# A change to a kernel

A Trainium2 kernel in raw Bass. Each change is traced through the code before it is run; then its result is given, and at the end why.

## The inputs

From the reference program:

~~~python
D_MODEL = 1024
BATCH = 1
SEQ = 256
DEPTH = 2
PLE_DIM = 256
MLA_HEADS = 8
MLA_NOPE = 64
MLA_ROPE = 32
MLA_V = 64
MLA_QK = MLA_NOPE + MLA_ROPE
MLA_Q_LORA = 384
MLA_KV_LORA = 128
ROPE_THETA = 10000.0
Q_BLOCK = 128
FNET_GROUPS = 4
GQA_Q_HEADS = 8
GQA_KV_HEADS = 2
GQA_GROUP = GQA_Q_HEADS // GQA_KV_HEADS
GQA_HEAD_DIM = 64
WINDOW = 128
WIN_BLOCK = 128
FFN_DIM = -(-8 * D_MODEL // (3 * 256)) * 256
RMS_EPS = 1e-6
IN_SPLITS = (MLA_Q_LORA, MLA_KV_LORA, MLA_ROPE,
             GQA_Q_HEADS * GQA_HEAD_DIM, GQA_KV_HEADS * GQA_HEAD_DIM, GQA_KV_HEADS * GQA_HEAD_DIM,
             D_MODEL, D_MODEL, D_MODEL)
IN_COLS = sum(IN_SPLITS)
N_HEADS = 16
HEAD_DIM = 64
ATTN_DIM = N_HEADS * HEAD_DIM
ROT_DIM = HEAD_DIM // 4
ROPE_THETA_2 = 500000.0
D_FF = 2816
FFN_RESIDUAL_WEIGHT = 0.5
N_A_LAYERS = DEPTH // 2
N_B_LAYERS = DEPTH - N_A_LAYERS
DILATION_PAIRS = ((128, 1), (512, 4), (2048, 16))
MOBA_BLOCK = 256
MOBA_TOPK = 3
MOBA_Q_CHUNK = 32
def setup_inputs(seed=0):
    out = dict(first_inputs(seed))
    for name, value in second_inputs(seed + 1).items():
        if name != "x":
            out[name + "_2"] = value
    return out
def setup_inputs(seed=0):
    import zlib
    import numpy as np
    out = dict(_drawn_inputs(seed))
    spreads = {}
    factors = {'mla_q_norm': 3.635,
     'gqa_sink': 5.743,
     'ffn1_norm_2': 8.0,
     'mix_norm_2': 8.0,
     'ffn2_norm_2': 8.0,
     'kv_norm_2': 8.0,
     'final_norm_2': 2.727}
    for name, (base, spread) in spreads.items():
        noise = np.random.default_rng([zlib.crc32(name.encode()), seed]).standard_normal(out[name].shape)
        drawn = base * np.exp(spread * noise) if base else spread * noise
        out[name] = __import__('jax').numpy.asarray(drawn.astype(out[name].dtype))
    for name, factor in factors.items():
        out[name] = (out[name] * factor).astype(out[name].dtype)
    return out
~~~

## The kernel

This version passes the check below. Parts that the changes do not touch are left out, as marked.

~~~python
import math
from collections import namedtuple
from contextlib import ExitStack
import numpy as np
import concourse.bass as bass
from concourse import mybir
P = 128
S = 256
T = S // P
D = 1024
DT = D // P
DEPTH = 2
# ... lines 13 to 15 left out
NOPE, ROPE, VD = 64, 32, 64
# ... lines 17 to 19 left out
G_HD, G_KV = 64, 2
THETA1 = 10000.0
FGROUPS = 4
FW = D // FGROUPS
# ... lines 24 to 31 left out
H2, HD2, ROT = 16, 64, 16
# ... lines 33 to 63 left out
TURNS_FFN = 3 * T
TURN_FFN2 = (("v", 4 + T), ("a", T), ("v", T))
TURN2 = runs(*TURN_FFN2, ("v", 4), ("a", 4), ("v", 4), ("a", 16), *TURN_FFN2, ("v", 4),
             *TURN_FFN2, ("v", 4), ("v", 4), ("a", 4), ("a", 16), *TURN_FFN2)
TURN_HI1 = runs(("1", 6), ("0", 28), ("1", 10), ("0", T), ("1", T), ("1", 4))
HI_FFN2 = (("1", 4 + T), ("0", T), ("1", T))
TURN_HI2 = runs(*HI_FFN2, ("1", 4), ("0", 24), *HI_FFN2, ("1", 4), *HI_FFN2, ("1", 4), ("0", 24), *HI_FFN2)
COLUMNS = NCH - 2
assert len(TURN_HI1) == len(TURN1) and len(TURN_HI2) == len(TURN2)
SCORE1 = runs(("a", H1), ("v", H1))
SCORE2 = runs(("v", 2 * H2))
CLASSES = {
    "half": (HALF1, HALF2),
    "turn": (TURN1, TURN2),
    "score": (SCORE1, SCORE2),
    "gu": ("v" * (2 * NCH), "v" * (2 * NCH * 4)),
    "pair": ("v" * H1, "v" * H2),
# ... lines 81 to 86 stand in the diff
START_WORDS = START_FREQ + ROPE // 2
WARM_SHORT, WARM_LONG, WARM_START = 6, 3, 10
AHEAD_ONE, AHEAD_TWO = 6, 3
BASE = 1
BY_DMA = ("landed", "gain_in", "aux_in")
PER_LAYER = dict(
    landed=32 * UNITS1 // SLOTS, hi=UNITS1, lo=UNITS1,
    half_done=len(HALF1), turn_done=len(TURN1), score_done=2 * H1, gu_done=2 * NCH, pair_done=H1,
    half_hi=3 * FGROUPS, mirror_hi=FGROUPS, mirror_lo=FGROUPS, turn_hi=TURN_HI1.count("1"), pair_hi=H1,
    first_hi=2, mask_abs=1, p_hi=1, p_lo=1, squared=14, inverse=14, gain_in=48, aux_in=32, silu=2 * T + COLUMNS,
    inner_hi=COLUMNS, inner_lo=COLUMNS, times=2 * COLUMNS, low_half=2 * COLUMNS, spread=T,
    h_ready=6, c_ready=2, x_ready=6, e_ready=2, merged=2,
    out_lo=1, seam_lo=1, second_lo=1, eg_part=1, q_ready=2, k_ready=1, kv_late=1, q_products=T, kc_ready=1, shift=2 * H1, expd=H1, probs=2 * H1, alibi=H1,
    v_link=40, g_link=15, trig=1,
)
for _c, (_one, _) in CLASSES.items():
    for _e in SPIN:
# ... lines 104 to 106 left out
def unit_ends():
# ... lines 108 to 133 left out
    def values(hf):
        return [*wide(2, hf), *wide(2, hf + 2)]
    two = ffn(0, 0) + wide(4, 2) + wide(4, 4) + values(6) + wide(4, 10)
    two += ffn(2 * NCH, 12) + wide(4, 14) + ffn(4 * NCH, 16)
    two += wide(4, 18) + values(20) + wide(4, 24) + ffn(6 * NCH, 26)
    return one, two, per_layer
ENDS1, ENDS2, PER_LAYER["used"] = unit_ends()
class Ready:
    def __init__(self, before=None, amid=None, rest=None, seam=False, rows_first=(), in_parts=None, part_there=None):
        self.before = before or (lambda t, kt: None)
        self.amid = amid or (lambda t, kt: None)
        self.rest = rest or (lambda t, kt: None)
# ... lines 146 to 151 left out
class Place:
    def __init__(self):
        self.layer = None
        self.chunk = None
    def at(self, name, n):
        key = {"landed": "landed", "gain_in": "gain_in"}.get(name.rstrip("0123456789"), name)
        per = PER_LAYER[key]
        if self.layer is None:
            v = DEPTH * per + n
        elif n >= 0:
            v = self.layer * per + n
        else:
            assert DEPTH == 2
            v = self.layer * (per + n)
        if self.chunk is not None:
            v = v + self.chunk * PER_CHUNK[key]
        return v if key in BY_DMA else v + BASE
    def read(self, cls, k):
        one, two = CLASSES[cls]
        if self.layer is None and k >= 0:
# ... lines 172 to 176 left out
    def end_of(self, u):
        if self.layer is None and u >= 0:
# ... lines 179 to 187 left out
def two_blocks(nc, A, out):
    ctx = ExitStack()
    with ctx:
# ... lines 191 to 200 left out
        both = sb("act", [P, DT, 2, S], F32R)
        act_hi, act_lo = both[:, :, 0, :], both[:, :, 1, :]
# ... lines 203 to 209 left out
        probT = sb("probT", [P, 2, T, S])
# ... lines 211 to 229 left out
        with block1:
# ... lines 231 to 247 left out
            v1 = b1("v1", [P, T, H1, VD])
# ... lines 249 to 256 left out
        with block2:
# ... lines 258 to 262 left out
            qT2 = b2("qT2", [P, H2 // 2, S])
            kT2 = b2("kT2", [P, H2 // 2, S])
            o2_hi = b2("o2_hi", [P, DT, S], F32R)
            o2_lo = b2("o2_lo", [P, DT, S], F32R)
        ps = ctx.enter_context(nc.psum_tensor("ps", [P, 8, 512], F32))
        hq = h[:, 0:T * H1 * QK].rearrange("p (t h c) -> p t h c", t=T, h=H1)
        ht = h[:, :].rearrange("p (t n) -> p t n", t=T)
        junk = prob[:, :, :, :].rearrange("p a t n -> p (a t n)")
        start_in = junk[:, 0:START_WORDS]
        first_cols = start_in[:, 0:D]
        first_col = start_in[:, START_COL:START_POS]
        posq = start_in[:, START_POS:START_FREQ].bitcast(I32)
        freq = start_in[:, START_FREQ:START_WORDS]
        flat_alibi = alibi[:, :, :, :].rearrange("p a t n -> p (a t n)")
        late_products = 4 * T * (H1 // 2) * (ROPE // 2)
        dist_at = alibi[:, :, :, :].rearrange("p a t n -> p (a t n)")
        ki = dist_at[:, 0:2 * S].bitcast(I32).rearrange("p (a n) -> p a n", a=2)
        kf = probT[:, :, :, :].rearrange("p a t n -> p (a t n)")[:, 0:2 * S].rearrange("p (a n) -> p a n", a=2)
        df = dist_at[:, 2 * S:4 * S].rearrange("p (t n) -> p t n", t=T)
        def fa_place(g):
            return 32 * (FGROUPS - 1 - g)
# ... lines 284 to 293 stand in the diff
                    flat[:, 2 * S:4 * S].rearrange("p (j n) -> p j n", j=CH // P))
        sems = {}
        def sem(name):
            if name not in sems:
                sems[name] = ctx.enter_context(nc.semaphore(name))
            return sems[name]
        counted = [sem(name) for name in PER_LAYER if name not in BY_DMA]
        landed = [sem(f"landed{s}") for s in range(SLOTS)]
        s_in = {n: sem(f"in_{n}") for n in ("start", "turned1", "x0", "x1", "const", "mask", "out", "out_r")}
        s_first = [sem(f"first_in{u}") for u in range(2)]
        s_setup = sem("setup")
        s_setup_g = sem("setup_g")
        s_parts = sem("parts")
        s_ident = sem("ident_ready")
        s_end_left = sem("end_left")
        s_out_half = sem("out_half")
        s_added_half = sem("added_half")
# ... lines 311 to 321 left out
        def unit_words(u):
# ... lines 323 to 327 left out
            return {U_UKV: 1024, U_DFT: 2 * 3 * FCOLS}.get(u, UW)
        @blk.sync
        def _(sp):
# ... lines 331 to 390 left out
            for li in range(DEPTH):
                w.layer = li
# ... lines 393 to 435 left out
            w.layer = None
# ... lines 437 to 480 left out
        def _(pe):
# ... lines 482 to 492 left out
            def turn_hi_there(k):
                flags = TURN_HI2 if w.layer is None else TURN_HI1
# ... lines 495 to 544 left out
            def unit_product(u, t, kt, parts, start, stop, ready=None, by_halves=False):
# ... lines 546 to 553 left out
                ready.before(t, kt)
                return product(parts, start, stop,
                               weights_lo=(lambda: low_weights_there(u, ready)) if t == 0 and ready.seam else None,
                               amid=lambda i: ready.amid(t, kt + i), rows_lo=lambda: ready.rest(t, kt), rows_first=kt in ready.rows_first and t == 0,
                               half=(lambda: unit_hi_there(u)) if t == 0 and by_halves else None,
                               by_turns=w.layer == 0 and t == 0 and by_halves)
# ... lines 560 to 569 left out
            def rows(k, name, n, src=None, ahead=AHEAD_TWO, first_turned=False, rows_first=(), in_parts=None,
# ... lines 571 to 582 left out
                def before(t, kt):
                    if kt == 0:
                        turn_tile(t)
                    if kt % 4 == 0:
                        turn_hi_there(k + 2 * t + kt // 4)
                def amid(t, kt):
                    if kt == ahead:
# ... lines 590 to 592 left out
                def rest(t, kt):
                    if kt % 4 == 0:
                        was_read("turn", k + 2 * t + kt // 4)
# ... lines 596 to 616 left out
            def ffn(u, gu, tn, hf, ready, between=None, by_columns=False):
# ... lines 618 to 640 left out
                def columns(u, gu, first=False):
                    def split_there(buf, half):
                        return buf[:, (u + half) % SLOTS, :].rearrange("p (k g n) -> p k g n", k=4, g=2)
                    def high(half, g):
                        unit_hi_there(u + half)
                        vh = split_there(whi, half)
                        for j in range(CH // P):
# ... lines 648 to 656 left out
                            for k in range(4):
                                nc.tensor.matmul(ps[:, 2 * g + j, :], vh[:, k, g, j * P:(j + 1) * P],
                                                 both[:, 4 * half + k, :, :],
# ... lines 660 to 683 left out
                def down_banks_there():
                    for t in range(T):
                        free_before("half", hf + t)
                        if w.layer is not None:
                            was_read("half", hf - 1)
                def down_by_columns(u, tn):
# ... lines 690 to 692 left out
                    for n, done in ((0, s_end_left), (1, sem("half_done"))):
                        cols = slice(n * 512, (n + 1) * 512)
# ... lines 695 to 745 left out
            def head(i, sc, tn, q, k, v, causal):
                def score_bank():
                    free_before("score", sc)
                    if not causal and i == 4:
                        was_read("turn", TN_K + 2)
                        was_read("turn", TN_K + 3)
                    if not causal and sc == H1:
                        was_read("turn", TN_QC + 1)
                        was_read("turn", TN_KC + 1)
                def score(t):
                    cols = (t + 1) * P if causal else S
                    return nc.tensor.matmul(ps[:, sc % 2, t * S:t * S + cols], q[t], k[:, 0:cols],
                                            start=True, stop=True)
                def turn_probs():
                    if causal:
                        was_read("turn", tn - 1)
                    else:
                        free_before("turn", tn)
                    bank = 2 if causal else 2 + tn % 2
                    pe.wait_ge(sem("probs"), w.at("probs", sc + 1))
                    for kt in range(T):
                        for t in range(kt if causal else 0, T):
                            last = nc.tensor.transpose(ps[:, bank, kt * S + t * P:kt * S + (t + 1) * P],
# ... lines 769 to 784 stand in the diff
                for one in pair:
                    one.score_bank()
                for t in range(T):
                    for one in pair:
                        last = one.score(t)
                        if t == T - 1:
                            last.then_inc(sem("score_done"), 1)
            def outputs(*some):
                for one in some:
                    one.output_bank()
                for even, odd in zip(some[0::2], some[1::2]):
                    for kt in range(T):
                        even.output(kt)
                        last = odd.output(kt)
                    last.then_inc(sem("pair_done"), 1)
            def attend(heads, values, others):
                n = len(heads)
                for s in range(n):
                    if s % 2 and s + 2 < n:
                        scores(heads[s + 1], heads[s + 2])
                    if s == 2:
# ... lines 806 to 813 stand in the diff
                        others[s]()
            def attend_beside(heads, others, singles, beside_first):
                n = len(heads)
                assert len(others) == n
                scores(heads[0])
                others[0]()
                for s in range(n):
                    if s + 1 < singles:
                        scores(heads[s + 1])
                    elif s % 2 and s + 2 < n:
                        scores(heads[s + 1], heads[s + 2])
                    if s in OUTPUTS_AT:
                        outputs(*heads[2 * OUTPUTS_AT[s][0]:2 * OUTPUTS_AT[s][-1] + 2])
                    if s == 0:
                        beside_first()
                    heads[s].turn()
                    if 0 < s < n - 1:
                        others[s + 1]()
# ... lines 832 to 837 left out
            def layer1():
                ready = rows(TN_MIX, "h_ready", 0, ahead=AHEAD_ONE, first_turned=True, second_turned=w.layer == 0,
                             rows_first=(0, 4) if w.layer == 0 else (4,), in_parts=U_Z + 1 if w.layer else None,
                             part_there=seam_half_there)[0]
                def second_there(t, kt):
                    if t == 0 and kt == 2:
# ... lines 844 to 846 left out
                high_first = Ready(amid=second_there if w.layer else None, seam=True, rows_first=(4,),
                                   in_parts=U_Z + 2 if w.layer else None, part_there=second_half_there)
# ... lines 849 to 914 left out
                def over_tokens(g):
# ... lines 916 to 924 left out
                    for t in range(T):
                        for part, c0 in ((0, FCOLS), (1, 2 * FCOLS)):
                            a = fa_place(g) + part * FW
                            parts.append(([bank[:, 0:wide]], fa_hi[:, t, a:a + P], fa_lo[:, t, a:a + P],
                                          [dh[:, t, c0:c0 + wide]], [dl[:, t, c0:c0 + wide]]))
                    last = product(parts, True, True, rows_lo=width_lo_there)
                    if g == FGROUPS - 1:
                        rows_ = slice(fa_place(g) + FW + P, fa_place(0) + FW + P + 1)
                        last = product([([bank[0:fa_place(0) + 1, S:2 * S]], fa_hi[:, t, rows_], fa_lo[:, t, rows_],
# ... lines 934 to 951 left out
                heads = []
                for i in range(H1):
                    heads.append(head(i, i, TN_HEAD + i, halves2(qT[0:QK, i, :]), kT[0:QK, i, :],
                                      v1[:, :, i, :], False))
                for i in range(H1):
                    n, odd = i // (H1 // G_KV), i % 2
                    part = slice(G_HD * odd, G_HD * (odd + 1))
                    heads.append(head(i, H1 + i, TN_HEAD + H1 + i, halves2(qcT[part, i // 2, :]),
                                      kcT[part, 0 if n == odd else 1, :],
# ... lines 961 to 979 left out
                others = [lambda: over_tokens(0)]
                for g in range(1, FGROUPS):
                    others += [lambda g=g: over_width(g), lambda g=g: over_tokens(g)]
                others += [lambda i=i: half_job(i, act_hi, act_lo) for i in range(4)]
# ... lines 984 to 988 left out
                others += [first_branch, *branch[1:]]
                attend_beside(heads, others, H1, beside_first)
                def last_head(t, kt):
                    if (t, kt) == (0, 1):
                        outputs(heads[-2], heads[-1])
                def pairs_read(t, kt):
                    if kt == 0:
                        was_read("pair", H1 - T + t)
# ... lines 997 to 1029 left out
            w.layer = 0
            pe.sem_inc(sem("turn_done"), 2 * T)
            stay_warm(WARM_START, 7)
            for li in range(DEPTH):
                w.layer = li
                layer1()
            w.layer = None
# ... lines 1037 to 1067 left out
            def beside(steps, ready=None):
                first = ready or AT_ONCE
                def amid(t, kt):
                    first.amid(t, kt)
                    if (t, kt) in steps:
                        steps[t, kt]()
                return Ready(first.before, amid, first.rest, first.seam)
            def heads_here(sc):
                nonlocal tn
                heads = []
                for i in range(H2):
                    part = slice(HD2 * (i % 2), HD2 * (i % 2 + 1))
                    heads.append(head(i, sc + i, tn + i, halves2(qT2[part, i // 2, :]), kT2[part, i // 2, :],
                                      v2[:, :, i * HD2:(i + 1) * HD2], True))
                tn += H2
                return heads
# ... lines 1084 to 1100 left out
            def output_block(p, pair, tiles=range(T)):
                unit, k = u + p // 2, p % 2
                if 0 in tiles:
                    was_read("pair", pair + p)
                    if k == 0:
                        unit_there(unit)
                vh, vl = u_view(whi, unit, 2, D), u_view(wlo, unit, 2, D)
                for t in tiles:
                    if p == 0:
                        free_before("half", hf + t)
                    last = product([([ps[:, 4 + 2 * t + n, :] for n in range(2)],
                                     o2_hi[:, p, t * P:(t + 1) * P], o2_lo[:, p, t * P:(t + 1) * P],
                                     [vh[:, k, n * 512:(n + 1) * 512] for n in range(2)],
                                     [vl[:, k, n * 512:(n + 1) * 512] for n in range(2)])], p == 0, p == DT - 1)
                    if p == DT - 1:
                        last.then_inc(sem("half_done"), 1)
                    elif (k, t) == (1, T - 1):
                        last.then_inc(sem("used"), 1)
            def last_block(p, pair, t, n):
                unit, k = u + p // 2, p % 2
                if (t, n) == (0, 0):
                    was_read("pair", pair + p)
                wh, wl = (buf[:, k, n * 512:(n + 1) * 512] for buf in (u_view(whi, unit, 2, D), u_view(wlo, unit, 2, D)))
                return product([([ps[:, 4 + 2 * t + n, :]], o2_hi[:, p, t * P:(t + 1) * P],
                                 o2_lo[:, p, t * P:(t + 1) * P], [wh], [wl])], False, True)
            def mix(heads, pair, hi, lo, steps, nth):
                nonlocal u, hf
                ready, turn_rows = h_rows(AHEAD_ONE)
                for j in range(2):
                    for t in range(T):
                        value_block(0, j, t, hi, lo, steps)
                values, uv, uo, ho = hf, u, u + 4, hf + 2 * T
                def value_late(j, t):
                    nonlocal u, hf
                    u, hf = uv, values
                    value_block(1, j, t, hi, lo)
# ... lines 1137 to 1149 stand in the diff
                pe.wait_ge(s_row_half, nth)
                turn_rows.half(0)
                last_block(last, pair, 1, 1).then_inc(sem("half_done"), 1)
                pe.wait_ge(sem("h_ready"), w.at("h_ready", hr - 1))
                turn_rows.half(1)
                u, hf = uo + 4, ho + T
                return ready
            ready = ffn_here(h_rows(AHEAD_ONE, 1)[0])
            wide_here(act_hi, act_lo, ready)
            turn_q, last_q = head_turner("q_ready", 1, q2)
            wide_here(act_hi, act_lo, beside({(0, 4 + e): lambda e=e: turn_q(e) for e in range(4)}))
            turn_k, last_k = head_turner("k_ready", 1, k2)
            heads = heads_here(0)
            def first_score():
                for k in (last_q - 1, last_q, last_k - 1, last_k):
                    was_read("turn", k)
                scores(heads[0], heads[1])
            def beside_values(turner, tile=0):
                steps = {(0, tile, 1 + e): lambda e=e: turner(e) for e in range(2)}
                steps.update({(1, 0, 2 + e): lambda e=e: turner(2 + e) for e in range(2)})
                steps[1, 1, 3] = first_score
                return steps
            ready = mix(heads, 0, act_hi, act_lo, beside_values(turn_k, 1), 1)
# ... lines 1173 to 1179 left out
            heads = heads_here(H2)
            ready = mix(heads, H2 // 2, o2_hi, o2_lo, beside_values(turn_q), 2)
            ffn_here(ready)
        def stat_of(w, n):
            return n % PER_LAYER["squared"] if w.layer is not None else n
# ... lines 1185 to 1190 left out
        def _(act):
            w = Place()
            done = [0]
            def split(n, halves=False, ended=False):
                for _ in range(n):
                    u = done[0]
                    if w.layer is None and u == len(ENDS2):
# ... lines 1198 to 1205 left out
                    words = unit_words(u) if w.layer is not None else UW
                    in_two = halves or (w.layer is not None and UNITS1 <= u < UNITS1 + 2)
                    half = words // 2 if in_two else 0
                    if in_two:
                        nc.scalar.activation(whi[:, u % SLOTS, 0:half], raw[:, u % SLOTS, 0:half], ACT.Copy)\
# ... lines 1211 to 1213 left out
                    nc.scalar.activation(whi[:, u % SLOTS, half:words], raw[:, u % SLOTS, half:words], ACT.Copy)\
                        .then_inc(sem("hi"), 1)
                    done[0] += 1
            def turned_hi(k, dst, n=4, bank=None):
                act.wait_ge(sem("turn_done"), w.at("turn_done", k + 1))
                bank = 2 + k % 2 if bank is None else bank
                nc.scalar.activation(dst, ps[:, bank, 0:n * P].rearrange("p (j c) -> p j c", j=n),
                                     ACT.Copy).then_inc(sem("turn_hi"), 1)
            def turned_copy(k, dst, n=4, rows=P, bank=None):
                act.wait_ge(sem("turn_done"), w.at("turn_done", k + 1))
                bank = 2 + k % 2 if bank is None else bank
                nc.scalar.activation(dst, ps[0:rows, bank, 0:n * P].rearrange("p (j c) -> p j c", j=n),
                                     ACT.Copy).then_inc(sem("turn_read_a"), 1)
# ... lines 1227 to 1242 left out
            def ffn(gu, tn, norm, between=None):
# ... lines 1244 to 1252 left out
                def columns_hi(n):
                    act.wait_ge(sem("times"), w.at("times", nth * 2 * COLUMNS + n))
                    nc.scalar.activation(hid_hi[:, :, :], hid[:, :, :], ACT.Copy).then_inc(sem("inner_hi"), 1)
                def inner_there(c):
                    act.wait_ge(sem("inner_lo"), w.at("inner_lo", nth * COLUMNS + c))
                def low_half(n, dst, g):
                    act.wait_ge(sem("gu_done"), w.at("gu_done", gu + n))
                    nc.scalar.activation(dst[:, :, :], ps[:, 2 * g:2 * g + 2, S:2 * S], ACT.Copy)\
# ... lines 1261 to 1296 left out
            def exps(i, scale=None, sink_h=None, causal=False):
                _, nm, sm, _, es = soft_of(i)
                if causal:
                    _, name, k = w.read("score", i)
                    act.wait_ge(sem(name), w.at(name, k))
                else:
                    act.wait_ge(sem("shift"), w.at("shift", i + 1))
                if sink_h is not None:
                    nc.scalar.activation(es, nm, ACT.Exp, bias=sink[:, sink_h:sink_h + 1])
                for t in range(T):
                    cols = (t + 1) * P if causal else S
                    src = prob[:, i % PROBS, t, 0:cols] if scale is None else ps[:, i % 2, t * S:t * S + cols]
                    last = nc.scalar.activation(prob[:, i % PROBS, t, 0:cols], src, ACT.Exp, bias=nm[:, t:t + 1],
                                                scale=scale or (-1.0 if causal else 1.0),
                                                accum_out=sm[:, t:t + 1])
                last.then_inc(sem("expd" if scale is None else "score_read_a"), 1)
            def probs_turned(sc, tn, causal):
# ... lines 1314 to 1327 stand in the diff
                square(1, xs[:, 1, :])
            def layer1():
                square_second()
                split(1)
                for t in range(T):
                    act.wait_ge(sem("half_read_v"), w.at("half_read_v", HF_Z + t + 1))
                    square(2 + 2 * t, zs[:, t, 0:Q_LORA])
                    square(3 + 2 * t, zs[:, t, Q_LORA:LORA])
                split(2)
                act.wait_ge(s_setup, ANGLE_STEPS)
                nc.scalar.activation(cs1[:, :, :, :], angles[:, :, :, :], ACT.Sin).then_inc(sem("trig"), 1)
                for t in range(T):
                    turned_hi(TN_C + t, co_hi[:, :, t * P:(t + 1) * P])
                split(2)
                cols = H1 * QK // 2
                for j in range(2):
                    for t in range(T):
# ... lines 1345 to 1347 left out
                        nc.scalar.activation(h[:, t * 2 * cols + j * cols:t * 2 * cols + (j + 1) * cols],
                                             half_bank(HF_UQ + 2 * j + t)[:, 0:cols], ACT.Copy)\
# ... lines 1350 to 1352 left out
                def split_part(c):
# ... lines 1354 to 1358 left out
                    part = slice(c * unit_words(u) // 2, (c + 1) * unit_words(u) // 2)
                    ins = nc.scalar.activation(whi[:, u % SLOTS, part], raw[:, u % SLOTS, part], ACT.Copy)
# ... lines 1361 to 1363 left out
                early = slice(0, H1 // 2)
                for t in range(T):
                    half_there(HF_UKV + t)
                    kv = half_bank(HF_UKV + t, 2).rearrange("p (h c) -> p h c", h=H1)
                    nc.scalar.activation(kfull[:, t, early, 0:NOPE], kv[:, early, 0:NOPE], ACT.Copy)
                    nc.scalar.activation(v1[:, t, early, :], kv[:, early, NOPE:NOPE + VD], ACT.Copy)\
# ... lines 1370 to 1377 left out
                def tokens_hi(g):
# ... lines 1379 to 1381 left out
                    if g == FGROUPS - 1:
                        nc.scalar.activation(four_hi[:, 2 * g + 1, 0:1], bank[:, 0:1], ACT.Copy)
                        nc.scalar.activation(four_hi[:, 2 * g + 1, 1:S], bank[:, S - 1:0:-1], ACT.Copy)\
                            .then_inc(sem("mirror_hi"), 1)
                    else:
                        nc.scalar.activation(four_hi[:, 2 * g + 1, :], bank[:, S:0:-1], ACT.Copy)\
                            .then_inc(sem("mirror_hi"), 1)
                    last = nc.scalar.activation(four_hi[:, 2 * g, :], bank[:, 0:S], ACT.Copy)
                    if g == FGROUPS - 1:
                        act.wait_ge(sem("mirror_hi"), w.at("mirror_hi", FGROUPS))
                        for q in range(FGROUPS):
                            row = fa_place(q)
                            last = nc.scalar.activation(four_hi[0:1, 2 * q + 1, :], bank[row:row + 1, S:2 * S], ACT.Copy)
# ... lines 1395 to 1402 left out
                heads = 2 * H1
                def head_exps(i):
                    if i < H1:
                        exps(i, scale=float(QK) ** -0.5)
                    elif i < heads:
# ... lines 1408 to 1428 left out
                for s in range(heads + 1):
# ... lines 1430 to 1432 left out
                    for pair in OUTPUTS_AT.get(s, ()):
                        pair_hi(pair, (co_hi if pair < H1 // 2 else oc_hi)[:, pair % (H1 // 2), :])
                    if s < heads:
# ... lines 1436 to 1439 left out
                        if 0 < s < heads - 1:
# ... lines 1441 to 1455 left out
                nc.scalar.activation(hid_hi[:, :, :], probT[:, 0, :, :], ACT.Copy).then_inc(sem("p_hi"), 1)
# ... lines 1457 to 1461 left out
                def copy_proj(t):
                    half_there(HF_PROJ + t)
                    src = ps[:, 4 * t:4 * t + 2, :].rearrange("p b n -> p (b n)")
                    nc.scalar.activation(gate[:, t, :], src, ACT.Copy).then_inc(sem("half_read_a"), 1)
# ... lines 1466 to 1508 left out
            w.layer = 0
            def first_hi(t):
                for g, (there, n) in enumerate(((s_turned, t + 1), (sem("h_ready"), w.at("h_ready", t + 1)))):
                    act.wait_ge(there, n)
                    nc.scalar.activation(act_hi[:, 4 * g:4 * g + 4, t * P:(t + 1) * P],
                                         ht[:, t, g * 512:(g + 1) * 512].rearrange("p (j c) -> p j c", j=4),
                                         ACT.Copy).then_inc(sem("turn_hi"), 1)
# ... lines 1516 to 1525 left out
            with act.Fori(0, DEPTH) as li:
                w.layer = li
# ... lines 1528 to 1530 left out
            w.layer = None
# ... lines 1532 to 1573 left out
                                     scale=scale_of(w, norm + t)).then_inc(sem("half_read_a"), 1)
            def turn_queries(between=0):
                nonlocal tn
                for t in range(T):
                    for g in range(2):
                        turned_copy(tn + 2 * t + g, qT2[:, 4 * g:4 * g + 4, t * P:(t + 1) * P])
                    if t == 0:
                        split(between)
                tn += 4
            def attend(sc, norm):
                nonlocal tn, hf
                copy_values(0, 0, norm)
                exps(sc, causal=True)
                copy_values(0, 1, norm)
                split(1)
                for s in range(1, H2 + 2):
                    if s < H2:
# ... lines 1591 to 1598 stand in the diff
                    if s in (2, 8, 12):
                        split(1)
                    if s == H2:
                        split(1, halves=True, ended=True)
                    if s in (3, 4):
                        copy_values(1, s - 3, norm)
                tn += H2
                hf += 2 * T
            tn += 4
            square_second()
            ffn_here(lambda: None)
            next_rows()
            copy_out(q2, sq - T)
            copy_out(k2, sq - T, early=turn_queries)
            tn += 4
            split(1)
            attend(0, sq - T)
# ... lines 1616 to 1629 left out
            attend(H2, shared)
# ... lines 1631 to 1635 left out
            for c in range(2):
                cols = slice(c * 512, (c + 1) * 512)
# ... lines 1638 to 1645 left out
            nc.scalar.activation(ht[:, 1, 512:D], ht[:, 1, 512:D], ACT.Copy, scale=scale_of(w, n))\
# ... lines 1647 to 1650 left out
        def _(dve):
# ... lines 1652 to 1658 left out
            def split(n):
                for _ in range(n):
                    u = done[0]
                    if w.layer is None and u == len(ENDS2):
                        return
                    dve.wait_ge(sem("hi"), w.at("hi", u + 1))
                    words = unit_words(u) if w.layer is not None else UW
# ... lines 1666 to 1683 left out
            def turned_rows_lo(k, t=None, lo=act_lo, hi=act_hi, groups=range(2)):
                for tt in range(T) if t is None else (t,):
                    for g in groups:
                        at = (slice(None), slice(4 * g, 4 * g + 4), slice(tt * P, (tt + 1) * P))
# ... lines 1688 to 1703 left out
            def ffn(gu, tn, norm, share, first=None, then=None):
# ... lines 1705 to 1733 left out
                def turned_part(k, t, lo, hi, bank=None):
                    at = (slice(None), slice(None), slice(t * P, (t + 1) * P))
                    turned_lo(k, lo[at], hi[at], CH // P, bank)
                late_row = w.layer is None and gu == 0
# ... lines 1738 to 1772 left out
            def shifts(i, add=None, scale=1.0, sink_h=None, causal=False):
# ... lines 1774 to 1783 left out
                if sink_h is None:
                    for t in range(T):
                        cols = (t + 1) * P if causal else S
# ... lines 1787 to 1792 left out
                for t in range(T):
                    cols = (t + 1) * P if causal else S
                    last = nc.vector.tensor_tensor_reduce(
                        out=prob[:, i % PROBS, t, 0:cols], in0=ps[:, i % 2, t * S:t * S + cols],
                        in1=add[:, t, 0:cols], scale=scale, scalar=-3e38, op0=ALU.add, op1=ALU.max,
                        accum_out=mx[:, t:t + 1])
                last.then_inc(sem("score_read_v"), 1)
                _, name, n = w.read("score", i)
                dve.wait_ge(sem(name), w.at(name, n))
                nc.vector.tensor_scalar(nm, mx, sink[:, sink_h:sink_h + 1], -1.0, ALU.max, ALU.mult)\
                    .then_inc(sem("shift"), 1)
            def normalise(i, ready, with_sink=False, causal=False):
                _, _, sm, rs, es = soft_of(i)
                dve.wait_ge(sem(ready[0]), w.at(*ready))
                if with_sink:
                    link(nc.vector.tensor_tensor(sm, sm, es, ALU.add))
                link(nc.vector.reciprocal(rs, sm))
                for t in range(T):
                    cols = (t + 1) * P if causal else S
                    last = nc.vector.tensor_scalar(prob[:, i % PROBS, t, 0:cols], prob[:, i % PROBS, t, 0:cols],
                                                   rs[:, t:t + 1], None, ALU.mult)
# ... lines 1814 to 1820 stand in the diff
                _, name, k = w.read("half", hf)
                dve.wait_ge(sem(name), w.at(name, k))
                nc.vector.tensor_tensor(xs[:, t, :], xs[:, t, :], ht[:, t, :], ALU.add)\
                    .then_inc(sem("x_ready"), 1)
            def gained_half(n, g, hf, t, norm):
                dve.wait_ge(sem("squared"), w.at("squared", n + 1))
                dve.wait_ge(sem(f"gain_in{g % 2}"), w.at(f"gain_in{g % 2}", 16 * ((g + 1) // 2)))
                nc.vector.scalar_tensor_tensor(ht[:, t, :], half_bank(hf, 2), scale_of(w, norm), gains[:, g % 2, :],
                                               ALU.mult, ALU.mult).then_inc(sem("half_read_v"), 1)
            def add_inverse(n, hf, t):
                _, name, k = w.read("half", hf)
                dve.wait_ge(sem(name), w.at(name, k))
                inverse_there(n)
                nc.vector.scalar_tensor_tensor(xs[:, t, :], ht[:, t, :], stat[:, stat_of(w, n), 1:2], xs[:, t, :],
                                               ALU.mult, ALU.add).then_inc(sem("x_ready"), 1)
            def norm_x(g, t, ready):
                dve.wait_ge(sem("x_ready"), w.at("x_ready", ready))
                gained(g, ht[:, t, :], xs[:, t, :]).then_inc(sem("h_ready"), 1)
            def layer1():
# ... lines 1840 to 1883 left out
                for t in range(T):
                    at = (slice(None), slice(None), slice(t * P, (t + 1) * P))
# ... lines 1886 to 1901 left out
                def split_part(c):
# ... lines 1903 to 1905 left out
                    part = (slice(None), u % SLOTS, slice(c * half, (c + 1) * half))
# ... lines 1907 to 1947 left out
                late_heads = slice(H1 // 2, H1)
                for t in range(T):
# ... lines 1950 to 1952 left out
                    last = nc.vector.tensor_copy(v1[:, t, late_heads, :], kv[:, late_heads, NOPE:NOPE + VD])
# ... lines 1954 to 1959 left out
                heads = 2 * H1
# ... lines 1961 to 1965 left out
                def head_shifts(i):
                    if i < H1:
                        shifts(i, scale=float(QK) ** -0.5)
                    elif i < heads - 1:
# ... lines 1970 to 1972 left out
                        if i == heads - 2:
# ... lines 1974 to 1984 left out
                    if i < heads:
                        normalise(i, ("score_read_a", i + 1) if i < H1 else ("expd", i - H1 + 1), i >= H1)
                def other(x):
# ... lines 1988 to 1994 left out
                    for c, t in {5: ((0, 0), (0, 1)), 7: ((1, 0),), 8: ((1, 1),)}.get(x, ()):
# ... lines 1996 to 2009 left out
                for s in range(heads + 1):
                    head_shifts(s + 1)
                    for pair in OUTPUTS_AT.get(s, ()):
                        k = pair % (H1 // 2)
                        hi, lo = (co_hi, co_lo) if pair < H1 // 2 else (oc_hi, oc_lo)
                        pair_lo(pair, lo[:, k, :], hi[:, k, :])
                    if s == H1 - 2:
                        split(1)
                    if s + 1 < heads and s + 2 not in behind_shift:
# ... lines 2019 to 2033 left out
                rest(hid_lo[:, :, :], probT[:, 0, :, :], hid_hi[:, :, :]).then_inc(sem("p_lo"), 1)
# ... lines 2035 to 2038 left out
                kept = [(slice(None), (U_OUT + 1) % SLOTS, slice(c * UW // 2, (c + 1) * UW // 2)) for c in range(2)]
# ... lines 2040 to 2104 left out
                kept = [(slice(None), u % SLOTS, slice(c * UW // 2, (c + 1) * UW // 2)) for c in range(2)]
# ... lines 2106 to 2118 left out
                kept = [(slice(None), u % SLOTS, slice(c * UW // 2, (c + 1) * UW // 2)) for c in range(2)]
# ... lines 2120 to 2123 left out
            def turn_of(i):
                return TN_HEAD + i if w.layer is not None else head_turns[i]
            half_hi = 0
            w.layer = 0
# ... lines 2128 to 2142 left out
            def first_lo(u):
                for words, there in ((slice(0, UW // 2), "first_hi"), (slice(UW // 2, UW), "hi")):
# ... lines 2145 to 2165 left out
            with dve.Fori(0, DEPTH) as li:
                w.layer = li
# ... lines 2168 to 2172 left out
            w.layer = None
# ... lines 2174 to 2189 left out
            def first_tile_by_halves(nth):
                for c in range(2):
                    cols = slice(c * 512, (c + 1) * 512)
# ... lines 2193 to 2206 left out
            def split_half(c):
# ... lines 2208 to 2212 left out
                cols = slice(c * UW // 2, (c + 1) * UW // 2)
# ... lines 2214 to 2239 left out
                tn, gu = tn + TURNS_FFN, gu + 2 * NCH
            def turn_keys(between=0):
                nonlocal tn
                for t in range(T):
                    for g in range(2):
                        turned_copy(tn + 2 * t + g, kT2[:, 4 * g:4 * g + 4, t * P:(t + 1) * P])
                split(between)
                tn += 4
            def attend(sc, mask_n):
                nonlocal tn
                dve.wait_ge(s_in["mask"], 16 * mask_n)
                for i in range(H2):
                    head_turns[sc + i] = tn + i
                for s in range(H2 + 3):
                    if s == H2 - 2:
                        shifts(sc + s, add=mask, scale=float(HD2) ** -0.5, causal=True)
                    if 1 <= s <= H2 and s % 2 == 0:
# ... lines 2257 to 2264 stand in the diff
                    if s in (1, 5, 7, 11, 16):
                        split(1)
                    if s > H2:
                        split_half(s - H2 - 1)
                tn += H2
            tn += 4
            ffn_here()
            add_and_norm(0.5)
            split(8)
            hf += 4 * T
            tn += 4
            turn_keys(between=1)
            attend(0, 1)
            add_and_norm()
            ffn_here()
            add_and_norm(0.5, o2_lo, o2_hi)
            for t in range(T):
# ... lines 2282 to 2295 left out
            attend(H2, 2)
# ... lines 2297 to 2300 left out
            for c, there in ((0, s_end_left), (1, None)):
                cols = slice(c * 512, (c + 1) * 512)
# ... lines 2303 to 2316 left out
        def _(pool):
# ... lines 2318 to 2376 left out
            def layer1(li):
# ... lines 2378 to 2382 left out
                pool.wait_ge(sem("pair_done"), w.at("pair_done", 0))
# ... lines 2384 to 2393 left out
                for j in range(2):
                    pool.wait_ge(sem("half_read_a"), w.at("half_read_a", 2 * j + 2))
                    some = slice(j * nh, (j + 1) * nh)
# ... lines 2397 to 2412 left out
                pool.wait_ge(sem("pair_done"), w.at("pair_done", H1))
                pool.dma_start(probT[:, 0, :, :], A["p_turned"][bass.ds(li, 1), :, :, :]
# ... lines 2415 to 2424 left out
                late = slice(3 * D // 4, D)
# ... lines 2426 to 2446 left out
            w.layer = 0
# ... lines 2448 to 2483 left out
            for li in range(DEPTH):
                w.layer = li
# ... lines 2486 to 2488 left out
            w.layer = None
# ... lines 2490 to 2499 left out
            def rotate_heads(buf, ready, after, n_ready):
                v = buf[:, :, :].rearrange("p t (h c) -> p t h c", h=H2)
                for t in range(T):
                    one = slice(t, t + 1)
                    pool.wait_ge(sem("half_read_a"), w.at("half_read_a", after - T + t + 1))
                    halves = (v[:, one, :, 0:ROT // 2], v[:, one, :, ROT // 2:ROT])
                    rotate(halves, halves, cs2[:, 0, one], cs2[:, 1, one], H2, ROT // 2, ready)
# ... lines 2507 to 2560 left out
def device_arrays(inputs):
# ... lines 2562 to 2588 left out
    arrays.update(constants)
# ... lines 2590 to 2601 left out
~~~

## The check

Each version is built for the chip and then run in the instruction-level simulator with its race detector on. The run must end, and the outputs must be finite and agree with the reference within bounds. A version can fail by a data race, a semaphore race, a deadlock, NaN or inf, wrong values, a read of memory that it has not written, or a refusal by the build. The simulator fills memory that was never written with NaN and refuses most reads of bytes that still belong to an earlier tile.

## Change 1, to the kernel above

~~~diff
--- before.py
+++ after.py
@@ -81,6 +81,7 @@
 }
 PROBS = 3
 OUTPUTS_AT = {2: (0,), 4: (1,), 6: (2,), 10: (3, 4), 14: (5, 6), 16: (7,)}
+CAUSAL_AT = {3: (0,), 7: (1, 2), 11: (3, 4), 15: (5, 6), 17: (7,)}
 START_COL = D
 START_POS = START_COL + DT
 START_FREQ = START_POS + T
@@ -284,10 +285,10 @@
         def width_parts(buf, t, g):
             two = buf[:, t, :].rearrange("p (a n) -> p a n", a=2)
             return two[:, :, fa_place(g):fa_place(g) + P + 1]
-        def probs_place(sc, causal):
-            if causal:
-                return probT[:, sc % 2]
+        def probs_place(sc):
             return probT[:, sc % 4] if sc % 4 < 2 else probT_more[:, sc % 4 - 2]
+        def causal_place(pair):
+            return slice(pair % 2 * S, (pair % 2 + 1) * S)
         def scale_places(w):
             flat = q2[:, 0, :] if w.layer is None else dist_at
             return (flat[:, 0:S], flat[:, S:2 * S].rearrange("p (t n) -> p t n", t=T),
@@ -769,16 +770,18 @@
                                                        prob[:, sc % PROBS, t, kt * P:(kt + 1) * P], ident[:, :])
                     last.then_inc(sem("turn_done"), 1)
                 pair, odd = sc // 2, sc % 2
+                starts = [together[0] for together in CAUSAL_AT.values()]
                 def output_bank():
                     if not odd and not causal:
                         free_before("pair", pair)
-                    if not odd and causal and pair % (H2 // 2):
+                    if not odd and causal and pair % (H2 // 2) and sc % H2 // 2 in starts:
                         was_read("pair", pair - 1)
                     was_read("turn", tn)
                 def output(kt):
                     c0 = kt * P if causal else 0
-                    o = ps[VD * odd:VD * (odd + 1), 3 if causal else 5 + 2 * (pair % 2), c0:S]
-                    return nc.tensor.matmul(o, v[:, kt], probs_place(sc, causal)[:, kt, c0:S],
+                    rows_ = slice(VD * odd, VD * (odd + 1))
+                    o = ps[rows_, 3, causal_place(pair)] if causal else ps[rows_, 5 + 2 * (pair % 2), 0:S]
+                    return nc.tensor.matmul(o[:, c0:S], v[:, kt], probs_place(sc)[:, kt, c0:S],
                                             start=kt == 0, stop=kt == T - 1)
                 return Head(score_bank, score, turn_probs, output_bank, output)
             def scores(*pair):
@@ -806,8 +809,8 @@
                         was_read("half", values + T - 1)
                     if s == 2 + n // 2:
                         was_read("half", values + 2 * T - 1)
-                    if s % 2 and s >= 3:
-                        outputs(heads[s - 3], heads[s - 2])
+                    if s in CAUSAL_AT:
+                        outputs(*heads[2 * CAUSAL_AT[s][0]:2 * CAUSAL_AT[s][-1] + 2])
                     if s >= 1:
                         heads[s - 1].turn()
                     if s in others:
@@ -1137,13 +1140,14 @@
                     u, hf = uo, ho
                 others = {2 * j + t: lambda j=j, t=t: value_late(j, t) for j in range(2) for t in range(T)}
                 last = H2 // 2 - 1
-                others.update({2 * p + 4 + t: lambda p=p, t=t: output_block(p, pair, (t,))
-                               for p in range(last - 1) for t in range(T)})
+                others.update({(2 * p + 6 if p else 4) + t: lambda p=p, t=t: output_block(p, pair, (t,))
+                               for p in range(last - 2) for t in range(T)})
                 attend(heads, values, others)
                 heads[-1].turn()
-                output_block(last - 1, pair, (0,))
+                output_block(last - 2, pair, (0,))
                 outputs(heads[-2], heads[-1])
-                output_block(last - 1, pair, (1,))
+                output_block(last - 2, pair, (1,))
+                output_block(last - 1, pair)
                 last_block(last, pair, 0, 0).then_inc(s_out_half, 1)
                 last_block(last, pair, 0, 1).then_inc(sem("half_done"), 1)
                 last_block(last, pair, 1, 0)
@@ -1314,14 +1318,16 @@
                 act.wait_ge(sem("turn_done"), w.at("turn_done", tn + 1))
                 bank = ps[:, 2 if causal else 2 + tn % 2, :].rearrange("p (k n) -> p k n", k=T)
                 if causal:
-                    nc.scalar.activation(probs_place(sc, True)[:, 0, :], bank[:, 0, :], ACT.Copy)
-                    nc.scalar.activation(probs_place(sc, True)[:, 1, P:S], bank[:, 1, P:S], ACT.Copy)\
+                    nc.scalar.activation(probs_place(sc)[:, 0, :], bank[:, 0, :], ACT.Copy)
+                    nc.scalar.activation(probs_place(sc)[:, 1, P:S], bank[:, 1, P:S], ACT.Copy)\
                         .then_inc(sem("turn_read_a"), 1)
                 else:
-                    nc.scalar.activation(probs_place(sc, False), bank, ACT.Copy).then_inc(sem("turn_read_a"), 1)
+                    nc.scalar.activation(probs_place(sc), bank, ACT.Copy).then_inc(sem("turn_read_a"), 1)
             def pair_hi(pair, dst):
-                act.wait_ge(sem("pair_done"), w.at("pair_done", pair + 1))
-                src = ps[:, 3 if w.layer is None else 5 + 2 * (pair % 2), 0:S]
+                together = [both for both in CAUSAL_AT.values() if pair % (H2 // 2) in both][0]
+                last = pair - pair % (H2 // 2) + together[-1] if w.layer is None else pair
+                act.wait_ge(sem("pair_done"), w.at("pair_done", last + 1))
+                src = ps[:, 3, causal_place(pair)] if w.layer is None else ps[:, 5 + 2 * (pair % 2), 0:S]
                 nc.scalar.activation(dst, src, ACT.Copy).then_inc(sem("pair_hi"), 1)
             def square_second():
                 act.wait_ge(sem("x_ready"), w.at("x_ready", 0))
@@ -1591,8 +1597,7 @@
                         exps(sc + s, causal=True)
                     if s == 5:
                         split(1)
-                    if s >= 2 and s % 2:
-                        pair = (s - 2) // 2
+                    for pair in CAUSAL_AT.get(s, ()):
                         pair_hi((sc // 2) + pair, o2_hi[:, pair, :])
                     if 1 <= s <= H2:
                         probs_turned(sc + s - 1, tn + s - 1, True)
@@ -1814,7 +1819,7 @@
                 last.then_inc(sem("probs"), 1)
             def pair_lo(pair, dst, hi):
                 dve.wait_ge(sem("pair_hi"), w.at("pair_hi", pair + 1))
-                src = ps[:, 3 if w.layer is None else 5 + 2 * (pair % 2), 0:S]
+                src = ps[:, 3, causal_place(pair)] if w.layer is None else ps[:, 5 + 2 * (pair % 2), 0:S]
                 rest(dst, src, hi).then_inc(sem("pair_read_v"), 1)
             def residual(n, g, hf, t):
                 scaled(n, g, ht[:, t, :], half_bank(hf, 2)).then_inc(sem("half_read_v"), 1)
@@ -2257,8 +2262,7 @@
                         normalise(sc + s - 1, ("expd", sc + s), causal=True)
                     if s < H2 and s != H2 - 2:
                         shifts(sc + s, add=mask, scale=float(HD2) ** -0.5, causal=True)
-                    if s >= 4 and s % 2 == 0:
-                        pair = (s - 3) // 2
+                    for pair in CAUSAL_AT.get(s - 1, ()):
                         pair_lo(sc // 2 + pair, o2_lo[:, pair, :], o2_hi[:, pair, :])
                     if s <= H2 and s % 2:
                         normalise(sc + s - 1, ("expd", sc + s), causal=True)
~~~

### Trace

1. Hunks, in order.
- `CAUSAL_AT` is new: step s maps to causal pairs 0 / 1,2 / 3,4 / 5,6 / 7 at s = 3, 7, 11, 15, 17.
- `probs_place(sc)` gives causal heads four slots (`probT`, `probT_more`) instead of two. `causal_place(pair)` picks columns 0:256 or 256:512 of bank 3.
- `head`: `output_bank` waits on `pair` only at the first pair of a group. `output` writes the half-bank.
- `attend`: outputs are issued per group.
- `mix`: output blocks p = 1..4 move to later keys, and p = 5 moves after `attend`.
- ACT: `probs_turned` addresses, `pair_hi` wait and source, and its loop.
- DVE: `pair_lo` source and loop.

2. Shapes and names. In `output`, `o` is `ps[rows_, 3, slice]`, 64 × 256; `o[:, c0:S]` is 256 columns at kt = 0 and 128 at kt = 1. Pairs 0..7 all occur in `CAUSAL_AT`, so `[...][0]` in `pair_hi` also exists when layer 1 calls it, where `last = pair`. For the second causal call, pair 9 gives `9 - 1 + 2 = 10`, the end of group (1,2). Parity of `pair % 2` is the same for 1 and 9. These close.

3. Does a `start` of pair 2 spoil pair 1 in the same bank? The PSUM page of the Trainium skill says that a first matmul clears the written-bits of the whole bank on its quadrants, but not data. The loop in `outputs` runs kt = 0 and kt = 1 of pair 1 to the end before kt = 0 of pair 2. Pair 1 is complete, and nothing accumulates onto it later. Even and odd heads use partitions 0:64 and 64:128, so quadrants are disjoint. At kt = 1 columns 128:256 carry set bits from kt = 0, so they add. Values hold.

4. Does PE write bank 3 while it is read? At s = 7, pair 1 is a start, so `was_read("pair", 0)` holds PE until `pair_lo(0)`. Pair 2 has no wait, but no one reads until `pair_done` reaches `last + 1` = 3. At s = 11, pair 3 waits for pair 2's read, which DVE does after pair 1's. At s = 15, pair 5 waits for 4. After `attend`, pair 7 waits for 6. Each write group follows every earlier read.

5. Do ACT and DVE read bank 3 together? ACT at s = 7 issues `pair_hi(1)` on columns 256:512 and then `pair_hi(2)` on 0:256. DVE at s = 8 issues `pair_lo(1)` after `pair_hi` >= 2, with no wait on `pair_hi(2)`. So ACT's read for pair 2 and DVE's read for pair 1 are unordered, on one bank and the same quadrants. The PSUM page says such read/read pairs collide on silicon. The same holds at groups (3,4) and (5,6).
The bytes are disjoint and both accesses only read, so data cannot differ by order in a memory model. In DVE's queue `normalise(sc + 7)` and `shifts(sc + 8)` stand in front, which separates them usually but not certainly. A layer-1 form is close: `tokens_hi` raises `mirror_hi` after the reversed copy and then reads the same bank again; its DVE partner is left out. Whether the detector counts two reads as a conflict is not settled by printed lines. This stays open as a possible B.

6. Four probability slots. Heads 2..5 occupy slots 2, 3, 0, 1 when PE reaches s = 7. ACT writes head 4 into slot 0 at s = 5; head 0 was read by outputs at s = 3, and ACT's `pair_hi(0)` at s = 3 waited for that. ACT writes head 6 into slot 2 at s = 7 after `pair_hi(1)` waited for pairs 1 and 2. At s = 9 head 8 takes slot 0, and head 4 is done. At s = 11, outputs of heads 6..9 use slots 2, 3, 0, 1, and head 10 is written after the wait. At s = 15 it is heads 10..13, then head 14 into slot 2. The reuse is ordered throughout.

7. What memory is `probT_more` in this phase? Its allocation is left out; `probT` is an outer `sb`. If it belonged to `block1`, its bytes could meet `block2` buffers. The printed lines do not show it, so no finding follows. At kt = 1 only columns 128:256 are written and read (`P:S`, `c0:S`), so no unwritten part is read.

8. Circular waits at s = 7 and 8. PE: scores 8 and 9 need heads 6 and 7 read, which DVE does in `shifts` up to s = 7. Outputs of head 5 need `probs_turned(5)`, ACT s = 6. ACT s = 7 needs PE's `pair_done`; PE reaches it before `turn(6)`. Then `probs_turned(6)` needs `turn(6)`, which PE issues next. PE s = 8 calls `output_block(1)`, needing `pair_lo(1)`: DVE s = 8 first needs expd 7 (ACT s = 7, ahead of `pair_hi`) and scores 8 (PE s = 7). It resolves.

9. Moved blocks. p = 0 has keys 4 and 5; p = 1..4 have 8..15; keys 0..3 are `value_late`, with no clash. p = 2 at s = 10 finds pair 2 read at DVE s = 8; p = 3 at s = 12 needs DVE s = 12, whose `shifts(12)` uses scores from PE s = 11. p = 4 at 14 is ready.
The tail: `turn(15)`, block 5 tile 0 (pair 5 read at DVE s = 16), outputs of pair 7, block 5 tile 1, block 6, then `last_block(7)`, with `pair_lo(7)` at DVE s = 18, inside `range(H2 + 3)`. Every p from 0 to 7 occurs once per tile, in order.

10. `used` now comes later: p = 1 at s = 9 and p = 3 at s = 13. Could an ACT split wait on it in a circle? At ACT s = 8 and 12 `probs_turned` and `exps` precede `split(1)`, so PE can reach the next step's turn and its block. At s = 16, `probs_turned(15)` precedes the split, and block 5 needs only DVE work already ahead of its own split. No cycle appears.

11. Counts: `pair_done`, `pair_hi` and `pair_read_v` still rise once per pair, in ascending order on each engine; `half_done` order from blocks is unchanged.

12. Weighing. Slot reuse, accumulation and waits close. The riskiest new access is PE's second half of bank 3, closed against ACT by the wait on `last + 1` in `pair_hi`. What remains is the unordered read/read pair of step 5, a possible bank conflict, and the unseen home of `probT_more`. The forecast is a pass, with a data race as the main alternative.

Verdict before the run: it passes the check (chance of passing: 60 in 100).

### Result

The version failed with a data race.

~~~text
PsumBankConflict: PSUM bank conflict (core 0): DVE READ(ps) and the earlier Activation READ(ps) both use PSUM bank 3, partitions 0-31, and nothing orders them: the earlier instruction is Activation instruction #683 and engine DVE is only synchronized with Activation instructions through #682.
Prior Instruction I-9004 : ACT Activation wait:S[pair_done]>=20 out=[dt.float32r@o2_hi_set+512:[[2048, 128], [1, 256]]] in=[dt.float32@ps_set+1536:[[4096, 128], [1, 256]], 0, 1, 0] func=ActivationFunctionType.Copy  update:S[pair_hi]++1
Current Instruction I-11014 : DVE TensorTensor wait:S[pair_hi]>=19 out=[dt.float32r@o2_lo_set+256:[[2048, 128], [1, 256]]] in=[dt.float32@ps_set+1792:[[4096, 128], [1, 256]], dt.float32@o2_hi_set+256:[[2048, 128], [1, 256]]] op=AluOpType.subtract  update:S[pair_read_v]++1
~~~

## Trying a fix

Step 5 found it: I-9004 is `pair_hi(2)` (source 1536, `pair_done`>=20), I-11014 is `pair_lo(1)` (source 1792). Its `pair_hi`>=19 is 16 + 2 + 1, so pair 2's read is uncounted. `pair_lo` must wait for the group's last high copy, covering all groups.

~~~diff
--- before.py
+++ after.py
@@ -1819,5 +1819,7 @@
                 last.then_inc(sem("probs"), 1)
             def pair_lo(pair, dst, hi):
-                dve.wait_ge(sem("pair_hi"), w.at("pair_hi", pair + 1))
+                together = [both for both in CAUSAL_AT.values() if pair % (H2 // 2) in both][0]
+                last = pair - pair % (H2 // 2) + together[-1] if w.layer is None else pair
+                dve.wait_ge(sem("pair_hi"), w.at("pair_hi", last + 1))
                 src = ps[:, 3, causal_place(pair)] if w.layer is None else ps[:, 5 + 2 * (pair % 2), 0:S]
                 rest(dst, src, hi).then_inc(sem("pair_read_v"), 1)
~~~

`pair_lo(1)` now waits for `pair_hi` >= 20, after ACT's read for pair 2; groups (3,4) and (5,6) follow alike. ACT needs no DVE work between a group's two copies, so no cycle arises. The next group's PE writes still wait for the last `pair_read_v`. No count changes. The chief risk is something hidden after the first stop: the left-out home of `probT_more`, or a left-out wait on the later `used`. Chance of passing: 84 in 100.

The patched version passed the check.

The run bears out the missing wait: with `last + 1` in `pair_lo`, the check passes. The patch cures the fault and keeps the grouped outputs and four probability slots. It gives up the overlap of DVE's low part of a group's first pair with ACT's high copy of the second, which was the conflict itself. No other printed place needs it. The patched version was not run on a chip.

## Why change 1 failed

Two engines' accesses to one PSUM bank and the same partitions, reads included, need an order. Before the change PE held each causal pair after the first until `was_read("pair", pair - 1)`, so ACT could not read a pair before DVE had read the previous one.

The Trainium skill's PSUM page measures such reads as `PSUM_COLLISION` with mostly wrong data; on a chip, data would be at risk whenever they overlap (not run).

The trace in hindsight. Step 5 found the exact pair, the bank and the missing wait, then discounted them. Its sentence "both accesses only read, so data cannot differ by order in a memory model" sets aside the PSUM page that the step itself cites. That page says colliding reads mostly return wrong data, disjoint columns included.

The step's remark that `normalise` and `shifts` stand in front, "which separates them usually", concerns timing, which is not an order: `normalise(sc + 7)` needs only expd 8, which ACT raises before either `pair_hi`. For group (5,6) even less stands in front, since at DVE s = 16 the test `s < H2` fails and no `shifts` is issued.

Step 12 then weighed the conflict as merely possible. Comparing `pair + 1` in `pair_lo` with `last + 1` in `pair_hi` settles it without a run. Step 4 tested PE against readers and holds, and the patched version leaves those waits as they were.

To carry over. When a change lets two results share a PSUM bank and be drained as a group, check every pair of engines on that bank and quadrant, reads against reads included. Every two such accesses need an order, by a wait on either side. Where the first engine drains the group without waiting for the second, each drain by the second must wait for the first engine's last read of the group, not only for the read of its own half.
